# A change to a kernel

A Trainium2 kernel in raw Bass. Each change is traced through the code before it is run; then its result is given, and at the end why.

## The inputs

From the reference program:

~~~python
D_MODEL = 1024
BATCH = 1
SEQ = 512
DEPTH = 1
CHUNK = 64
SGU_BLOCK = 128
D_A = 1024
A_GROUPS = 8
A_GROUP_DIM = D_A // A_GROUPS
D_B = 1024
POOL_WINDOWS = (2, 4, 8, 16)
B_GROUPS = len(POOL_WINDOWS)
B_GROUP_DIM = D_B // B_GROUPS
D_C = 1024
CONV_WIDTH = 3
N_BRANCH = 3
SPLIT_SIZES = (D_A, D_A, D_A, D_B, D_B, D_C, D_C, D_C, D_C, N_BRANCH * D_MODEL)
N_IN = sum(SPLIT_SIZES)
SPLIT_OFFSETS = tuple(int(o) for o in np.cumsum(SPLIT_SIZES)[:-1])
RMS_EPS = 1e-6
LN_EPS = 1e-5
DEPTH_2 = 2
N_EVEN = (DEPTH_2 + 1) // 2
N_ODD = DEPTH_2 // 2
EPS = 1e-6
W_A = 1024
S5_GROUP = 16
S5_GROUPS = W_A // S5_GROUP
S5_STATE = 64
S5_DT_MIN = 1e-3
S5_DT_MAX = 1e-1
W_B = 1024
CONV_K = 31
EV_INNER = W_A + W_B
EV_IN = 2 * W_A + 3 * W_B
GLA_HEADS = 4
GLA_DV = 2048
GLA_DK = GLA_DV // 2
GLA_HK = GLA_DK // GLA_HEADS
GLA_HV = GLA_DV // GLA_HEADS
GLA_LOWRANK = 16
GLA_TAU = 16.0
GLA_CHUNK = 64
OD_IN = 2 * GLA_DK + 2 * GLA_DV + GLA_LOWRANK
_drawn_inputs = setup_inputs
def setup_inputs(seed=0):
    out = dict(first_inputs(seed))
    for name, value in second_inputs(seed + 1).items():
        if name != "x":
            out[name + "_2"] = value
    return out
def setup_inputs(seed=0):
    import zlib
    import numpy as np
    out = dict(_drawn_inputs(seed))
    spreads = {}
    factors = {'sgu_ln_g': 4.017,
     'sgu_ln_b': 8.0,
     'sgu_b': 3.22,
     'pool_b': 8.0,
     'conv_b': 8.0,
     's5_lambda_re_2': 200.0,
     's5_b_glu_2': 8.0,
     'conv_ln_b_2': 3.204,
     's5_lambda_im_2': 28.376,
     's5_log_dt_2': 30.528,
     's5_b_re_2': 38.88,
     's5_b_im_2': 39.656,
     's5_c_re_2': 39.024,
     's5_c_im_2': 38.84}
    for name, (base, spread) in spreads.items():
        noise = np.random.default_rng([zlib.crc32(name.encode()), seed]).standard_normal(out[name].shape)
        drawn = base * np.exp(spread * noise) if base else spread * noise
        out[name] = __import__('jax').numpy.asarray(drawn.astype(out[name].dtype))
    for name, factor in factors.items():
        out[name] = (out[name] * factor).astype(out[name].dtype)
    return out
~~~

## The kernel

This version passes the check below. Parts that the changes do not touch are left out, as marked.

~~~python
from contextlib import ExitStack
import numpy as np
import concourse.bass as bass
from concourse import mybir
F32 = mybir.dt.float32
F32R = mybir.dt.float32r
U32 = mybir.dt.uint32
ALU = mybir.AluOpType
ACT = mybir.ActivationFunctionType
P = 128
SEQ = 512
D = 1024
KT = D // P
TT = SEQ // P
NC = 512
# ... lines 16 to 20 left out
CONV_K = 31
CPAD = CONV_K - 1
# ... lines 23 to 42 left out
VEC = {n: i for i, n in enumerate(
    ["norm_g", "pool_b", "pool_scale", "conv_w0", "conv_w1", "conv_w2", "conv_b", "norm_pre0", "norm_pre1",
     "b_glu", "conv_b_2", "ln_g2", "ln_b2", "b_pw", "gla_norm_g"])}
# ... lines 46 to 48 left out
def _add(name, chunks=0, side=0, a=0, d=0, lo=None):
    JOBS.append((name, chunks, side, a, d, lo))
def _section(name, a=0, d=0, chunks=4):
    for u in range(2):
        _add(f"{name}.{u}", chunks, 0, a, d)
_add("params", side=1, a=5)
_add("h_t.0", side=4, lo=("h", 4))
_add("h_t.1", side=4, lo=("h", 8))
_section("a_v", a=4)
_add("c_t", side=1, a=8)
_section("a_u", a=4)
_section("a_z", a=4)
for _i in range(4):
    _add(f"w_t.{_i}", side=1, a=2, d=2)
_add("sgu_t", side=1, a=2)
_section("g0", a=4)
for _i in range(2):
    _add(f"k.{_i}", side=1, a=4)
for _i in range(2):
    _add(f"sgu.{_i}", side=1, d=4)
# ... lines 69 to 71 left out
for _i in range(2):
    _add(f"pool.{_i}", side=1, d=4)
# ... lines 74 to 82 left out
_add("u_t.0", side=4, lo=("h", 20))
_add("u_t.1", side=4, lo=("h", 24))
_add("b_vg.0", 4, 0, 4)
_add("b_vg.1", 4, 0, 4)
_section("a_in", a=4)
for _u in range(2):
    _add(f"s5_t.{_u}", side=1, a=4)
for _i in range(4):
    _add(f"s5_z.{_i}", side=1, a=4)
_add("b_vg.2", 4, 0, 4)
_add("b_vg.3", 4, 0, 4)
_section("a_z2", a=4)
_section("b_z2", a=4)
for _i in range(2):
    _add(f"s5_y.{_i}", side=4, a=4)
for _i in range(2):
    _add(f"y_t.{_i}", side=4, a=4)
_section("glu", a=4)
# ... lines 101 to 107 stand in the diff
_add("u2_t.1", side=4, lo=("h", 48))
_add("lr", a=1)
NAMES = [j[0] for j in JOBS]
def _sum(column, upto):
    return sum(j[column] for j in JOBS[:upto])
def chunks_before(name):
    return _sum(1, NAMES.index(name))
def used_after(name):
    return _sum(1, NAMES.index(name) + 1)
def side_after(name, k=0):
    i = NAMES.index(name)
    return _sum(2, i) + (k if k else JOBS[i][2])
def act_after(name, k=0):
    i = NAMES.index(name)
    return _sum(3, i) + (k if k else JOBS[i][3])
# ... lines 123 to 127 left out
PAIRED = {chunks_before(f"b_vg.{i}") + q for i in range(4) for q in range(4)}
def transfers(n, since=0):
    return sum(2 if m in PAIRED else 1 for m in range(n % RING, n + 1, RING) if m >= since)
SUM_FROM, SUM_TO = chunks_before("a_in.0"), chunks_before("ev_b.0")
# ... lines 132 to 142 left out
    before = 16 * transfers(N_STATIC - RING) + 32
# ... lines 144 to 149 left out
        self.eng, self.sem, self.n, self.base = eng, sem, 0, 0
# ... lines 151 to 154 left out
    def wait(self, n=None):
        self.eng.wait_ge(self.sem, self.base + (self.n if n is None else n))
def three_branch_s5_gla_kernel(nc, a, out):
    ctx = ExitStack()
    with ctx:
        def sem(name):
            return ctx.enter_context(nc.semaphore(name))
# ... lines 162 to 167 left out
        for name, size in (("WR", 16384), ("WH", 16384), ("WL", 16384), ("HH", 16384), ("HL", 16384),
                           ("YH", 16384), ("YL", 16384), ("R1", 17344), ("R2", 16384), ("R3", 16384),
# ... lines 170 to 178 left out
        HH = put("HH", "HH", [KT, SEQ], F32R)
        HL = put("HL", "HL", [KT, SEQ], F32R)
        YH = put("YH", "YH", [KT, SEQ], F32R)
        YL = put("YL", "YL", [KT, SEQ], F32R)
# ... lines 183 to 187 left out
        CH = put("CH", "R1", [KT, PPAD + SEQ])
        U = put("U", "R2", [KT, SEQ])
        X = put("X", "R3", [TT, D])
        WIN = put("WIN", "R3", [3, PPAD + SEQ])
        M = put("M", "R4", [KT, SEQ])
        XN1 = put("XN1", "R4", [TT, D])
        G = put("G", "R5", [KT, SEQ])
# ... lines 195 to 203 left out
        GRE = put("GRE", "YH", [PAIRS, 5, S5_GROUP])
        GNI = put("GNI", "YH", [PAIRS, 5, S5_GROUP], skip=10240)
        TM = put("TM", "YH", [PAIRS, 64], skip=20480)
        CRAW = put("CRAW", "YH", [8, 3, 64], skip=20480)
        KS = put("KS", "YH", [PAIRS // 2, T4, S5_GROUP], skip=28672)
# ... lines 209 to 221 left out
        STAT = put("STAT", "SMALL", [4, 4], skip=272)
        BNA = put("BNA", "SMALL", [4, 2], skip=336)
        EPS = put("EPS", "SMALL", [2], skip=368)
        BNS = put("BNS", "R6", [TT, 2, 6])
        CP = put("CP", "R1", [KT, CPAD + SEQ])
        UT = put("UT", "R2", [PAIRS, NCH])
        YA = put("YA", "R2", [KT, SEQ])
# ... lines 229 to 233 left out
        AZ = put("AZ", "R4", [KT, SEQ])
        BZ = put("BZ", "R5", [KT, SEQ])
        XN2 = put("XN2", "R5", [TT, D])
        MU = put("MU", "R6", [SEQ])
        RS = put("RS", "R6", [SEQ])
# ... lines 239 to 241 left out
        SQ = put("SQ", "R3", [KT, SEQ])
# ... lines 243 to 248 left out
        S = put("S", "YH", [2, PAIRS, NCH])
# ... lines 250 to 255 left out
        LWR = put("LWR", "R4", [KT, LOWRANK], skip=8192)
        LWH = put("LWH", "R4", [KT, P], F32R)
        LWL = put("LWL", "R4", [KT, P], F32R, skip=4096)
# ... lines 259 to 274 left out
        OH = put("OH", "YH", [4, SEQ], F32R)
        OL = put("OL", "YH", [4, SEQ], F32R, skip=8192)
# ... lines 277 to 281 left out
        def bank(name, m):
            return PS[:, 4 * (NAMES.index(name) % 2) + m, :]
# ... lines 284 to 288 left out
        w_hi, w_lo, weights_used = sem("w_hi"), sem("w_lo"), sem("weights_used")
        w_neg, w_summed = sem("w_neg"), [sem(f"w_summed{i}") for i in range(RING)]
        banks_act, banks_dve, side_done = sem("banks_act"), sem("banks_dve"), sem("side_done")
        act_seq, dve_seq, pool_seq = sem("act_seq"), sem("dve_seq"), sem("pool_seq")
        h_hi, h_lo, y_hi, y_lo = sem("h_hi"), sem("h_lo"), sem("y_hi"), sem("y_lo")
# ... lines 294 to 298 left out
        x_in = [sem(f"x_in{t}") for t in range(TT)]
        zeroed, lagged, tiles_done = sem("zeroed"), sem("lagged"), sem("tiles_done")
        consts = sem("consts")
        sq0, std0, xn0 = sem("sq0"), sem("std0"), sem("xn0")
        v_std, v_done = sem("v_std"), sem("v_done")
        m_acc, sq_used, ke_done = sem("m_acc"), sem("sq_used"), sem("ke_done")
        lam_exp, lam_ang, lam_sin, lam_den, lam_rec = (sem(n) for n in (
            "lam_exp", "lam_ang", "lam_sin", "lam_den", "lam_rec"))
        pool_g, pool_w, pool_t = sem("pool_g"), sem("pool_w"), sem("pool_t")
        pool_rep = sem("pool_rep")
        sgw_masked = sem("sgw_masked")
        tmp_free = sem("tmp_free")
        ya_ready, d_ready, yb_ready, pads = sem("ya_ready"), sem("d_ready"), sem("yb_ready"), sem("pads")
        cpads = sem("cpads")
        x1_done, xn1, sq1, std1, sq2, std2 = (sem(n) for n in (
# ... lines 314 to 321 stand in the diff
        gu_in = sem("gu_in")
        e_abs, g_scan, e_q, e_ke, e_d, dec_in, qd_done, kx_done, qx_done = (sem(n) for n in (
            "e_abs", "g_scan", "e_q", "e_ke", "e_d", "dec_in", "qd_done", "kx_done", "qx_done"))
        lr_out, g_out, kt_out, sc_out, d_out, o_out, ot_out = (sem(n) for n in (
            "lr_out", "g_out", "kt_out", "sc_out", "d_out", "o_out", "ot_out"))
        qk_copied, v_copied, r_copied, kt_copied = (sem(n) for n in (
            "qk_copied", "v_copied", "r_copied", "kt_copied"))
        g_read, ats_copied, on_done, y2_add = (sem(n) for n in (
            "g_read", "ats_copied", "on_done", "y2_add"))
        o_sq, o_std, o_f, o_hi, o_lo, rr_in, st_done = (sem(n) for n in (
            "o_sq", "o_std", "o_f", "o_hi", "o_lo", "rr_in", "st_done"))
        y2_zero = sem("y2_zero")
        sq5, std5, fin, fin_out, prow1_in = sem("sq5"), sem("std5"), sem("fin"), sem("fin_out"), sem("prow1_in")
        halves_done, y2_half, yg_done = sem("halves_done"), sem("y2_half"), sem("yg_done")
        def col(name, kt, n=1):
            c = 8 * VEC[name] + kt
            return PRM[:, c:c + n]
# ... lines 339 to 351 left out
        def _(sp):
# ... lines 353 to 355 left out
            rows = [("pool_b", 1), ("pool_scale", 1), ("conv_w", 3), ("conv_b", 1), ("norm_pre_2", 2), ("s5_b_glu_2", 1),
                    ("conv_b_2", 1), ("conv_ln_g_2", 1), ("conv_ln_b_2", 1), ("conv_b_pw_2", 1)]
            r0 = 8
            for name, n in rows:
# ... lines 360 to 385 left out
            def unit(name, src, col0, cols=NC):
                for q in range(4):
                    chunk(chunks_before(name) + q, src[q * 2 * P:(q + 1) * 2 * P, col0:col0 + cols])
            def vg_unit(i):
                unit(f"b_vg.{i}", ev_in, EV_IN["b_val"] + 256 * i, D + 256)
            def section(name, src, col0, rows=D):
                n0 = chunks_before(name + ".0")
                per = rows // (2 * P)
                if n0 < RING or summed(n0 + 4) or summed(n0 - 4):
                    for u in range(2):
                        if u and n0 < RING:
                            c_tables()
                        for q in range(per):
                            chunk(n0 + u * per + q, src[q * 2 * P:(q + 1) * 2 * P, col0 + u * NC:col0 + (u + 1) * NC])
                    return
                with sp.Fori(0, 2) as u:
                    for q in range(per):
                        slot = q % RING
                        sp.wait_ge(w_lo, u * per + (n0 + q - RING + 1))
                        sp.dma_start(WR[:, slot, :, :],
                                     src[q * 2 * P:(q + 1) * 2 * P, bass.ds(u * NC + col0, NC)]
                                     .rearrange("(k p) n -> p k n", p=P)).then_inc(w_loaded[slot], 16)
# ... lines 408 to 411 left out
            for m in (d_wt[:, 0], d_wt[:, 1], d_g[:, 0], d_g[:, 1], d_tm):
                for g in range(2):
                    rows, cols = slice(64 * g, 64 * g + 64), slice(64 - 64 * g, P - 64 * g)
                    sp.dma_start(m[rows, :, cols],
                                 TMP[rows, 0, 0:64].unsqueeze(1).to_broadcast([64, PAIRS, 64])).then_inc(zeros_out, 16)
# ... lines 417 to 421 left out
            sp.wait_ge(banks_act, act_after("w_t.3"))
# ... lines 423 to 469 left out
            unit("glu.0", a["s5_w_glu_2"][0], 0)
# ... lines 471 to 473 left out
            unit("glu.1", a["s5_w_glu_2"][0], NC)
            ev_out = a["ev_w_out_2"][0]
            section("ev_a", ev_out[0:D, :], 0)
            sp.wait_ge(sq_used, KT)
            sp.dma_start(X1[:, :, :], tokens(d_x1)).then_inc(x1_in, 16)
            sp.wait_ge(ya_gated, 8)
# ... lines 480 to 493 left out
            def in_rows(q, col, width):
                return od_in[q * 2 * P:(q + 1) * 2 * P, bass.ds(col, width)]
# ... lines 496 to 527 left out
        def _(pool):
# ... lines 529 to 531 left out
            pool.memset(EPS[:, 0:1], RMS_EPS).then_inc(consts, 1)
            pool.memset(EPS[:, 1:2], LN_EPS).then_inc(consts, 1)
# ... lines 534 to 566 left out
            pool.wait_ge(banks_act, act_after("params"))
# ... lines 568 to 630 left out
            pool.wait_ge(banks_act, act_after("c_t"))
# ... lines 632 to 656 left out
            pool.memset(CP[:, :, 0:CPAD], 0.0).then_inc(cpads, 1)
# ... lines 658 to 680 left out
            summands = {"a_in": ev_in[:, EV_IN["a_in"]:],
                        "a_z2": ev_in[:, EV_IN["a_z2"]:], "b_z2": ev_in[:, EV_IN["b_z2"]:], "glu": a["s5_w_glu_2"][0],
                        "ev_a": ev_out[0:D, :], "pw": a["conv_w_pw_2"][0]}
            def add_weights(job):
                name, u = job.split(".")
                for q in range(4):
                    n = chunks_before(job) + q
# ... lines 688 to 698 left out
            for job in UNITS:
                if summed(chunks_before(job)):
                    add_weights(job)
            pool.wait_ge(sq_used, KT)
            pool.wait_ge(z_norm, KT)
# ... lines 704 to 718 left out
        def _(act):
# ... lines 720 to 725 left out
            def split(count=4):
                for n in range(state["chunk"], min(state["chunk"] + count, N_STATIC)):
                    act.wait_ge(w_loaded[n % RING], 16 * transfers(n))
                    if n >= RING:
                        act.wait_ge(weights_used, n - RING + 1)
                    act.activation(WH[:, n % RING, :, :], WR[:, n % RING, :, :], ACT.Copy).then_inc(w_hi, 1)
                    if summed(n):
                        act.activation(WL[:, n % RING, :, :], WR[:, n % RING, :, :], ACT.Copy, scale=-1.0).then_inc(w_neg, 1)
                state["chunk"] = min(state["chunk"] + count, N_STATIC)
            def rms_tile(x, t, junk, sq, std):
                act.activation(junk, x, ACT.Square, accum_out=STAT[:, 0, t:t + 1]).then_inc(sq, 1)
                act.wait_ge(sq, t + 1)
                act.activation(STAT[:, 1, t:t + 1], STAT[:, 0, t:t + 1], ACT.Sqrt, scale=1.0 / D, bias=EPS[:, 0:1]).then_inc(std, 1)
            def load_sqrt():
                act.activation(BNA[:, 0, 0:1], EPS[:, 0:1], ACT.Sqrt)
            def turned(job, kt0, vec):
                for m in range(4):
                    act.wait_ge(side_done, side_after(job, m + 1))
                    act.activation(HH[:, kt0 + m, :], bank(job, m), ACT.Copy, scale=col(vec, kt0 + m)).then_inc(h_hi, 1)
            def hsplit(n, j0, count, value):
                for j in range(j0, j0 + count):
                    act.wait_ge(w_loaded[j % RING], value)
                    act.wait_ge(weights_used, n + (j - RING + 1))
                    act.activation(WH[:, j % RING, :, :], WR[:, j % RING, :, :], ACT.Copy).then_inc(w_hi, 1)
# ... lines 750 to 757 left out
            def value_gate(i):
                evac(f"b_vg.{i}", [CP[:, 2 * i + m, CPAD:] for m in range(2)], ACT.Copy)
# ... lines 760 to 768 left out
            def y_halves(ready, count, src, kts):
                for kt in kts:
                    act.wait_ge(ready, count(kt))
                    act.activation(YH[:, kt, :], src(kt), ACT.Copy).then_inc(y_hi, 1)
# ... lines 773 to 778 left out
            for i, n in enumerate((116, 128, 120)):
                act.activation(PRM[:, 128 * i:128 * i + n], bank("params", i)[:, 0:n], ACT.Copy).then_inc(banks_act, 1)
            act.activation(LS[:, 0:3, :].rearrange("p i r -> p (i r)"), bank("params", 3)[:, 0:96], ACT.Copy).then_inc(banks_act, 1)
            act.activation(DCOL[:, :], bank("params", 3)[:, 96:P], ACT.Copy).then_inc(banks_act, 1)
            act.wait_ge(banks_act, act_after("params"))
# ... lines 784 to 804 left out
            for i, (lags, sign) in enumerate(((GRE, 1.0), (GNI, -1.0))):
                for m in range(2):
                    for g in range(2):
                        half = slice(64 * g, 64 * g + 64)
                        src = bank("c_t", 2 * (i ^ g) + m).rearrange("p (r g q) -> p r g q", g=2, q=S5_GROUP)
                        act.activation(lags[half, 16 * m:16 * m + 16, 0, :], src[half, :, g, :], ACT.Copy, scale=sign).then_inc(banks_act, 1)
# ... lines 811 to 815 left out
            act.activation(STAT[:, 2, :], BNA[:, :, 1], ACT.Sqrt, bias=EPS[:, 1:2]).then_inc(v_std, 1)
            split()
            act.wait_ge(zeros_out, 16 * 10)
            via_tmp("a_z.0", ACT.Silu)
            split()
            via_tmp("a_z.1", ACT.Silu)
            act.wait_ge(pool_t, 1)
            for i in range(4):
                act.wait_ge(side_done, side_after(f"w_t.{i}"))
                for ri in range(2):
                    act.activation(WTS[0:64, ri, 8 * i:8 * i + 8, :],
                                   bank(f"w_t.{i}", 2 * ri)[0:64, :].rearrange("p (r n) -> p r n", r=8),
                                   ACT.Copy).then_inc(banks_act, 1)
            for m in range(2):
                if not m:
                    act.wait_ge(side_done, side_after("sgu_t"))
                act.activation(SGWT[:, 4 * m:4 * m + 4, :], bank("sgu_t", m).rearrange("p (g i) -> p g i", g=4),
                               ACT.Copy).then_inc(banks_act, 1)
# ... lines 834 to 838 left out
            for i in range(2):
# ... lines 840 to 842 left out
                for m in range(4):
                    half, r0 = slice(64 * (m % 2), 64 * (m % 2) + 64), 8 * (m // 2)
                    act.activation(KS[half, r0:r0 + 8, :, :], bank(f"k.{i}", m)[half, :].rearrange("p (r l q) -> p r l q", r=8, l=T4),
                                   ACT.Copy).then_inc(banks_act, 1)
# ... lines 847 to 850 left out
            evac("b_p.0", [CH[:, m, PPAD:] for m in range(4)], ACT.Copy)
            split()
            evac("b_p.1", [CH[:, 4 + m, PPAD:] for m in range(4)], ACT.Copy)
# ... lines 854 to 857 left out
            evac("b_z.0", [CH[:, m, PPAD:] for m in range(4)], ACT.Silu)
            split()
            evac("b_z.1", [CH[:, 4 + m, PPAD:] for m in range(4)], ACT.Silu)
# ... lines 861 to 869 left out
            evac("c_h.0", [CH[:, m, PPAD:] for m in range(4)], ACT.Copy)
            split()
            evac("c_h.1", [CH[:, 4 + m, PPAD:] for m in range(4)], ACT.Copy)
# ... lines 873 to 886 left out
            via_tmp("c_z.0", ACT.Silu)
            y_halves(tmp_free, lambda kt: 8 + kt + 1, lambda kt: U[:, kt, :], range(4))
            split()
            via_tmp("c_z.1", ACT.Silu)
# ... lines 891 to 893 left out
            for u in range(2):
                for kt in range(4 * u, 4 * u + 4):
                    act.wait_ge(m_acc, 8 + kt + 1)
                    act.activation(HH[:, kt, :], M[:, kt, :], ACT.Copy).then_inc(h_hi, 1)
                split()
            load_sqrt()
            act.wait_ge(h_lo, 16)
# ... lines 901 to 916 left out
            for u in range(2):
# ... lines 918 to 921 left out
                for j in range(T4):
                    act.activation(AS[:, u, :, j, :], bank(f"a_in.{u}", j).rearrange("p (g q) -> p g q", q=S5_GROUP),
                                   ACT.Copy).then_inc(banks_act, 1)
            for u in range(2):
                evac(f"s5_t.{u}", [UT[:, 16 * u + 4 * m:16 * u + 4 * m + 4, :].rearrange("p r c -> p (r c)")
                                   for m in range(4)], ACT.Copy)
            for i in range(4):
                act.wait_ge(side_done, side_after(f"s5_z.{i}"))
                for m in range(4):
                    r0 = 8 * i + 4 * (m % 2)
                    act.activation(S[:, m // 2, r0:r0 + 4, 1:NCH],
                                   bank(f"s5_z.{i}", m).rearrange("p (r c) -> p r c", c=NCH)[:, :, 0:NCH - 1],
                                   ACT.Copy).then_inc(banks_act, 1)
# ... lines 935 to 940 left out
            evac("a_z2.0", [AZ[:, m, :] for m in range(4)], ACT.Silu)
            split()
            evac("a_z2.1", [AZ[:, 4 + m, :] for m in range(4)], ACT.Silu)
# ... lines 944 to 946 left out
            evac("b_z2.0", [BZ[:, m, :] for m in range(4)], ACT.Silu)
            for m in range(4):
                act.wait_ge(side_done, side_after("s5_y.0", m + 1))
                act.activation(BZ[:, 4 + m, :], bank("b_z2.1", m), ACT.Silu).then_inc(banks_act, 1)
# ... lines 951 to 957 left out
            for i in range(2):
                for m in range(4):
                    act.wait_ge(side_done, side_after(f"y_t.{i}", m + 1))
                    src = bank(f"y_t.{i}", m).rearrange("p (t c) -> p t c", t=T4)
                    act.activation(YH[:, 4 * i + m, :].rearrange("p (c t) -> p t c", t=T4), src, ACT.Copy).then_inc(y_hi, 1)
                    act.activation(YA[:, 4 * i + m, :].rearrange("p (c t) -> p t c", t=T4), src, ACT.Copy).then_inc(banks_act, 1)
            def ya_halves(kts):
                for kt in kts:
                    act.wait_ge(tmp_free, 24 + kt + 1)
                    act.activation(HH[:, kt, :], YA[:, kt, :], ACT.Copy).then_inc(h_hi, 1)
            split()
            via_tmp("glu.0", ACT.Sigmoid, GLUV, bias=lambda m: col("b_glu", m))
            split()
            ya_halves(range(4))
            via_tmp("glu.1", ACT.Sigmoid, GLUV, bias=lambda m: col("b_glu", 4 + m))
            ya_halves(range(4, 8))
            split()
            act.wait_ge(h_lo, 32)
            evac("ev_a.0", [YO[:, m, 0:NC] for m in range(4)], ACT.Copy)
# ... lines 977 to 992 stand in the diff
                    split()
                for m in range(4):
                    kt = 4 * u + m
                    act.wait_ge(banks_dve, dve_after(f"pw.{u}", m + 1))
                    act.activation(HH[:, kt, :], BZ[:, kt, :], ACT.Copy).then_inc(h_hi, 1)
            split()
            load_sqrt()
            act.wait_ge(h_lo, 40)
            w0 = 16 * transfers(N_STATIC - RING) + 32
            for t in range(TT):
                act.wait_ge(banks_dve, dve_after("ev_b.1", t + 1))
                rms_tile(YO[:, t, :], t, XN2[:, t, :], sq3, std3)
                if t == TT - 1:
                    hsplit(N_STATIC, 0, 1, w0)
# ... lines 1007 to 1015 left out
            act.activation(LWH[:, :, 0:LOWRANK], LWR[:, :, :], ACT.Copy).then_inc(lw_hi, 1)
            act.wait_ge(gla_consts, 1)
            act.wait_ge(lr_out, 1)
            act.activation(LR[0:LOWRANK, :], PS[0:LOWRANK, 0, :], ACT.Copy).then_inc(banks_act, 1)
            A, B = [PS[:, m, :] for m in range(4)], [PS[:, 4 + m, :] for m in range(4)]
            def qk_out(n, banks):
                act.wait_ge(weights_used, n)
                for m in range(4):
                    act.activation(QK[:, m, :], banks[m], ACT.Copy).then_inc(qk_copied, 1)
            qk_out(N_STATIC + 4, B)
            junk = [KE[:, 0, :], KE[:, 1, :], QD[:, 0, :], QD[:, 1, :]]
            def head(h, last):
# ... lines 1028 to 1033 left out
                for m in range(2):
                    seq.wait(m + 1)
                    seq.inc(act.activation(ET[:, m, :], ET[:, m, :], ACT.Exp, scale=-1.0))
                for m in range(2):
                    seq.wait(m + 3)
                    act.activation(ET[:, m, :], ET[:, m, :], ACT.Ln, bias=1.0).then_inc(e_abs, 1)
                act.wait_ge(g_scan, h * 2 + 1)
                act.activation(ET[:, :, :], BC[:, :, :], ACT.Exp, scale=1.0 / GLA_TAU).then_inc(e_q, 1)
                act.activation(DEC[:, :, :], BC[:, :, :].rearrange("p k (c t) -> p k c t", t=CHUNK)[:, :, :, CHUNK - 1],
                               ACT.Exp, scale=1.0 / GLA_TAU).then_inc(dec_in, 1)
                act.wait_ge(qd_done, h + 1)
                act.activation(ET[:, :, :], BC[:, :, :], ACT.Exp, scale=-1.0 / GLA_TAU).then_inc(e_ke, 1)
                act.wait_ge(g_scan, h * 2 + 2)
                act.wait_ge(ke_done, h + 1)
                act.activation(ET[:, :, :], KX[:, :, :], ACT.Exp, scale=1.0 / GLA_TAU).then_inc(e_d, 1)
                hsplit(n, R_AT, 4, loaded(h, R_AT))
                act.wait_ge(weights_used, n + 4)
                for m in range(4):
                    act.activation(V2[:, m, :], A[m], ACT.Copy).then_inc(v_copied, 1)
                seq.inc(act.activation(STAT[:, 2, 0:1], EPS[:, 0:1], ACT.Silu))
                hsplit(n, QK_AT, 3, loaded(h, QK_AT, last))
                act.wait_ge(weights_used, n + 8)
                for m in range(4):
                    act.activation(RR[:, m, :], B[m], ACT.Silu).then_inc(r_copied, 1)
                act.wait_ge(kt_out, h + 1)
                for m in range(2):
                    act.activation(KTK[:, 2 * m:2 * m + 2, :, :].rearrange("p t k n -> p (t k n)"),
                                   A[m], ACT.Copy).then_inc(kt_copied, 1)
                seq.wait(5)
                seq.inc(act.activation(STAT[:, 2, 0:1], EPS[:, 0:1], ACT.Sqrt))
# ... lines 1064 to 1068 left out
                act.activation(STAT[:, 1, :], STAT[:, 0, :], ACT.Sqrt, scale=1.0 / HV, bias=EPS[:, 0:1]).then_inc(o_std, 1)
                if not last:
                    hsplit(n, out_at(last), 2, loaded(h, out_at(last)))
                for m in range(4):
                    act.wait_ge(o_f, h * 4 + (m + 1))
                    act.activation(OH[:, m, :], RR[:, m, :], ACT.Copy).then_inc(o_hi, 1)
# ... lines 1075 to 1080 left out
            for t in range(TT):
                for u in range(2):
# ... lines 1083 to 1085 left out
                    if u == 0:
                        act.wait_ge(sq5, 3 * t + 1)
                        act.activation(STAT[:, 1, t:t + 1], STAT[:, 0, t:t + 1], ACT.Copy, scale=1.0 / D, bias=RMS_EPS).then_inc(sq5, 1)
                act.wait_ge(sq5, 3 * t + 3)
                act.activation(STAT[:, 0, t:t + 1], STAT[:, 2, t:t + 1], ACT.Sqrt, scale=1.0 / D,
                               bias=STAT[:, 1, t:t + 1]).then_inc(std5, 1)
        @block.vector
        def _(dve):
            seq = Order(dve, dve_seq)
            state = {"chunk": 0, "via": 0}
            def split(count=4):
                for n in range(state["chunk"], min(state["chunk"] + count, N_STATIC)):
                    if summed(n):
                        continue
                    s = n % RING
                    dve.wait_ge(w_hi, n + 1)
                    dve.tensor_tensor(WL[:, s, :, :], WR[:, s, :, :], WH[:, s, :, :].bitcast(F32),
                                      ALU.subtract).then_inc(w_lo, SUM_TO - SUM_FROM + 1 if n == SUM_TO else 1)
                state["chunk"] = min(state["chunk"] + count, N_STATIC)
# ... lines 1105 to 1115 left out
            def turned(job, kt0, vec, version):
                for m in range(4):
                    kt = kt0 + m
                    dve.wait_ge(h_hi, 8 * version + kt + 1)
                    dve.scalar_tensor_tensor(HL[:, kt, :], bank(job, m), col(vec, kt), HH[:, kt, :].bitcast(F32),
                                             ALU.mult, ALU.subtract).then_inc(h_lo, 1)
# ... lines 1122 to 1127 left out
            def y_low(version, src, kts):
                for kt in kts:
                    dve.wait_ge(y_hi, 8 * version + kt + 1)
                    dve.tensor_tensor(YL[:, kt, :], src(kt), YH[:, kt, :].bitcast(F32), ALU.subtract).then_inc(y_lo, 1)
            def h_low(version, src, kts):
                for kt in kts:
                    dve.wait_ge(h_hi, 8 * version + kt + 1)
                    dve.tensor_tensor(HL[:, kt, :], src(kt), HH[:, kt, :].bitcast(F32), ALU.subtract).then_inc(h_lo, 1)
            def times_tmp(dsts, src=TMP):
                for i, (job, m, d) in enumerate(dsts):
                    dve.wait_ge(banks_act, act_after(job, m + 1))
                    dve.tensor_tensor(d, d, src[:, state["via"] % 2, :], ALU.mult).then_inc(tmp_free, 1)
                    state["via"] += 1
            def gate_value(i):
                times_tmp([(f"b_vg.{i}", 2 + m, CP[:, 2 * i + m, CPAD:]) for m in range(2)], GATEV)
# ... lines 1143 to 1146 left out
            dve.wait_ge(banks_act, act_after("params"))
# ... lines 1148 to 1156 left out
            for t in range(TT):
                dve.wait_ge(banks_act, act_after("a_v.1", t + 1))
# ... lines 1159 to 1188 left out
            for i in range(2):
                dve.wait_ge(banks_act, act_after(f"k.{i}"))
# ... lines 1191 to 1215 left out
            y_low(0, lambda kt: U[:, kt, :], range(8))
# ... lines 1217 to 1220 left out
            def windows(k):
                w = POOL_WINDOWS[k]
                for kt in (2 * k, 2 * k + 1):
                    dve.wait_ge(banks_act, act_after(f"b_p.{kt // 4}", kt % 4 + 1))
# ... lines 1225 to 1253 left out
            for i in range(2):
                done(f"pool.{i}")
                for m in range(4):
# ... lines 1257 to 1259 left out
                    dve.tensor_scalar(TMP[:, m % 2, :], bank(f"pool.{i}", m), col("pool_b", kt), col("pool_scale", kt),
                                      ALU.add, ALU.mult).then_inc(banks_dve, 1)
                    dve.wait_ge(banks_dve, dve_after(f"pool.{i}", m + 1))
                    if m == 0:
                        dve.wait_ge(banks_act, act_after(f"b_z.{i}"))
                    dve.tensor_tensor(CH[:, kt, PPAD:], CH[:, kt, PPAD:], TMP[:, m % 2, :], ALU.mult).then_inc(yb_ready, 1)
            dve.wait_ge(yb_ready, 8)
            y_low(1, lambda kt: CH[:, kt, PPAD:], range(8))
# ... lines 1268 to 1283 left out
            dve.wait_ge(banks_act, act_after("g1.1"))
# ... lines 1285 to 1288 left out
            for u in range(2):
                split()
                done(f"c_c.{u}")
                dve.wait_ge(banks_act, act_after(f"c_h.{u}"))
# ... lines 1293 to 1296 left out
                for m in range(4):
                    kt = 4 * u + m
                    dve.wait_ge(banks_dve, dve_after(f"c_c.{u}", m + 1))
                    seq.inc(dve.tensor_scalar(U[:, kt, :], CH[:, kt, PPAD:], col("conv_w2", kt), col("conv_b", kt), ALU.mult, ALU.add))
                for k, s in ((1, 1), (0, 2)):
                    first = seq.n - 3
                    for m in range(4):
                        kt = 4 * u + m
                        seq.wait(first + m)
                        seq.inc(dve.scalar_tensor_tensor(U[:, kt, :], CH[:, kt, PPAD - s:PPAD - s + SEQ], col(f"conv_w{k}", kt),
# ... lines 1307 to 1317 left out
            for u in range(2):
                dve.wait_ge(banks_dve, dve_after(f"c_b.{u}"))
                times_tmp([(f"c_z.{u}", m, U[:, 4 * u + m, :]) for m in range(4)])
                y_low(2, lambda kt: U[:, kt, :], range(4 * u, 4 * u + 4))
                split()
            dve.wait_ge(banks_act, act_after("g2.1"))
# ... lines 1324 to 1355 left out
            def taps():
                for kt0 in range(0, KT, 2):
# ... lines 1358 to 1362 left out
            def recurrence():
# ... lines 1364 to 1367 left out
                dve.wait_ge(banks_act, act_after("s5_z.3"))
# ... lines 1369 to 1421 left out
            def convolve(n):
                for kt, k, s in todo[conv["i"]:conv["i"] + n]:
                    w = PRM[:, 8 * (VEC_CONV + k) + kt:8 * (VEC_CONV + k) + kt + 1]
                    if k == 0:
                        dve.wait_ge(tmp_free, 18 + 2 * (kt // 2))
                        if kt >= 2:
                            dve.wait_ge(conv_done, kt - 1)
                        conv[s] = seq.inc(dve.tensor_scalar(TMP[:, s, :], CP[:, kt, 0:SEQ], w, col("conv_b_2", kt), ALU.mult, ALU.add))
                    else:
                        seq.wait(conv[s])
                        last = k == CONV_K - 1
                        o = dve.scalar_tensor_tensor(CP[:, kt, CPAD:] if last else TMP[:, s, :], CP[:, kt, k:k + SEQ], w,
                                                     TMP[:, s, :], ALU.mult, ALU.add)
                        if last:
                            o.then_inc(conv_done, 1)
                        else:
                            conv[s] = seq.inc(o)
                    conv["i"] += 1
            dve.wait_ge(m_acc, 16)
            def recur(states, us):
                while us > 0:
# ... lines 1443 to 1449 stand in the diff
            recur(s5, 21.0)
# ... lines 1451 to 1457 stand in the diff
                    dve.wait_ge(banks_act, act_after(f"y_t.{i}", m + 1))
                    dve.wait_ge(y_hi, 24 + kt + 1)
                    dve.tensor_tensor(YL[:, kt, :], YA[:, kt, :], YH[:, kt, :].bitcast(F32), ALU.subtract).then_inc(y_lo, 1)
                    convolve(1)
# ... lines 1462 to 1472 stand in the diff
            convolve(len(todo))
            split(SUM_TO - state["chunk"])
            done("mean")
            dve.wait_ge(conv_done, 8)
            for kt in range(KT):
                o = dve.tensor_tensor(CP[:, kt, CPAD:], CP[:, kt, CPAD:], bank("mean", 0), ALU.subtract)
# ... lines 1479 to 1491 stand in the diff
                done(f"pw.{u}")
                if u == 0:
                    dve.wait_ge(banks_act, act_after("b_z2.1"))
                for m in range(4):
                    kt = 4 * u + m
                    dve.scalar_tensor_tensor(BZ[:, kt, :], bank(f"pw.{u}", m), col("b_pw", kt), BZ[:, kt, :],
                                             ALU.add, ALU.mult).then_inc(banks_dve, 1)
                h_low(4, lambda kt: BZ[:, kt, :], range(4 * u, 4 * u + 4))
            split(3)
            dve.wait_ge(ya_gated, 8)
            dve.memset(LWH[:, :, :].bitcast(F32), 0.0).then_inc(lw_zero, 1)
            dve.memset(LWL[:, :, :].bitcast(F32), 0.0).then_inc(lw_zero, 1)
            dve.wait_ge(banks_act, act_after("ev_a.1"))
            done("ev_b.0")
            for t in range(TT):
# ... lines 1507 to 1539 left out
            def head(h, last):
# ... lines 1541 to 1583 left out
                def scale_rr(m):
                    dve.tensor_scalar(RR[:, m, :], RR[:, m, :], col("gla_norm_g", m), None, ALU.mult).then_inc(rr_in, 1)
# ... lines 1586 to 1663 left out
        def _(pe):
            state = {"n": 0}
            def free(name):
                i = NAMES.index(name)
                if i < 2:
                    return
                prev = JOBS[i - 2]
                if _sum(3, i - 1):
                    pe.wait_ge(banks_act, _sum(3, i - 1))
                if _sum(4, i - 1):
                    pe.wait_ge(banks_dve, _sum(4, i - 1))
                if prev[5]:
                    pe.wait_ge(h_lo if prev[5][0] == "h" else y_lo, prev[5][1])
# ... lines 1677 to 1682 left out
            def unit(n0, out_banks, acts, kt_ready, rows, tok=None, slot0=0, per=4, chunks=None, bank_ready=None,
                     by_tile=False):
                if by_tile:
                    for m in range(4):
                        for q in range(4):
                            if m == 0:
                                low_ready(n0 + q)
                            for kk in range(2):
                                kt = 2 * q + kk
                                if m == 0:
                                    kt_ready(kt)
                                for i, (wi, ai) in enumerate(halves):
                                    mm = pe.matmul(out_banks[m], tok(acts(kt)[ai], m), (WH, WL)[wi][:, q, kk, :],
                                                   start=(kt == 0 and i == 0), stop=(kt == KT - 1 and i == 2))
                            if m == 3:
                                mm.then_inc(weights_used, 1)
                            elif q == 3:
                                mm.then_inc(tiles_done, 1)
                    return
                for q in chunks or range(per):
                    s = (slot0 + q) % RING
                    low_ready(n0 + q)
                    for kk in range(2):
                        kt = 2 * q + kk
                        kt_ready(kt)
                        for m in range(4):
                            if bank_ready and kt == 0:
                                bank_ready(m)
                            for i, (wi, ai) in enumerate(halves):
                                w, x = (WH, WL)[wi], acts(kt)[ai]
                                if rows:
                                    st, mv = tok(x, m), w[:, s, kk, :]
                                else:
                                    st, mv = w[:, s, kk, m * P:(m + 1) * P], x
                                mm = pe.matmul(out_banks[m], st, mv, start=(kt == 0 and i == 0), stop=(kt == 2 * per - 1 and i == 2))
                    mm.then_inc(weights_used, 1)
# ... lines 1719 to 1724 left out
            def ready(s, version):
                return lambda kt: pe.wait_ge(s, 8 * version + min(kt, 7) + 1)
            H, Y = acts_of(HH, HL), acts_of(YH, YL)
            def section(name, acts, r, rows=False, tok=tile, per=4, units=(0, 1), by_tile=False):
                for u in units:
                    job = f"{name}.{u}"
                    free(job)
                    unit(chunks_before(job), [bank(job, m) for m in range(4)], acts, r if u == 0 else (lambda kt: None),
                         rows, tok, per=per, by_tile=by_tile and u == 1)
            def turn(job, srcs):
                free(job)
# ... lines 1736 to 1741 left out
            def turn_tokens(job, x, s):
                for i in range(2):
                    free(f"{job}.{i}")
                for t in range(TT):
                    pe.wait_ge(s, t + 1)
                    for kt in range(KT):
# ... lines 1748 to 1759 left out
            section("a_v", H, ready(h_lo, 0), rows=True)
            pe.wait_ge(c_in, 16 * 3)
            free("c_t")
# ... lines 1763 to 1767 left out
            section("a_u", H, ready(h_lo, 0))
            section("a_z", H, ready(h_lo, 0))
            pe.wait_ge(pool_w, 1)
            for i in range(4):
                free(f"w_t.{i}")
# ... lines 1773 to 1781 left out
            free("sgu_t")
# ... lines 1783 to 1785 left out
            section("g0", H, ready(h_lo, 0))
            pe.wait_ge(pool_g, 1)
            pe.wait_ge(pool_rep, 2)
            for i in range(2):
                free(f"k.{i}")
# ... lines 1791 to 1801 left out
            for i in range(2):
                free(f"sgu.{i}")
                if i == 0:
                    pe.wait_ge(banks_act, act_after("sgu_t"))
# ... lines 1806 to 1811 left out
            section("b_p", H, ready(h_lo, 0))
            section("w_a", Y, ready(y_lo, 0))
            section("b_z", H, ready(h_lo, 0))
            pe.wait_ge(pw_in, 16)
            for i in range(2):
                free(f"pool.{i}")
# ... lines 1818 to 1825 left out
            section("g1", H, ready(h_lo, 0))
            section("c_h", H, ready(h_lo, 0))
            section("w_b", Y, ready(y_lo, 1))
            section("c_c", H, ready(h_lo, 0))
            section("g2", H, ready(h_lo, 0))
            section("c_b", H, ready(h_lo, 0))
            section("c_z", H, ready(h_lo, 0))
            section("w_c", Y, ready(y_lo, 2))
            section("w_out", H, ready(h_lo, 1), rows=True, by_tile=True)
            turn_tokens("u_t", XN1, xn1)
            section("b_vg", H, ready(h_lo, 2), units=(0, 1))
            section("a_in", H, ready(h_lo, 2), rows=True, tok=strided)
            for u in range(2):
                pe.wait_ge(banks_act, act_after(f"a_in.{u}"))
                free(f"s5_t.{u}")
# ... lines 1841 to 1847 left out
            for i in range(4):
                free(f"s5_z.{i}")
                pe.wait_ge(banks_act, act_after("s5_t.0" if i < 2 else "s5_t.1"))
# ... lines 1851 to 1856 left out
            section("b_vg", H, ready(h_lo, 2), units=(2, 3))
            section("a_z2", H, ready(h_lo, 2))
            section("b_z2", H, ready(h_lo, 2))
            for i in range(2):
                free(f"s5_y.{i}")
# ... lines 1862 to 1866 left out
                    o = bank(f"s5_y.{i}", r // 4)[:, (r % 4) * P:(r % 4 + 1) * P]
                    pe.matmul(o, UT[:, pr, :], T6[i][:, r, :], start=True, stop=False)
                    pe.matmul(o, S[:, 0, pr, :], VT[i][:, 0, r, :], start=False, stop=False)
                    mm = pe.matmul(o, S[:, 1, pr, :], VT[i][:, 1, r, :], start=False, stop=True)
                    if r % 4 == 3:
                        mm.then_inc(side_done, 1)
            for i in range(2):
                turn(f"y_t.{i}", [[(YT[:, t, (4 * i + m) * P:(4 * i + m + 1) * P],
                                    lambda m=m: pe.wait_ge(banks_act, act_after(f"s5_y.{i}", m + 1))) for t in range(T4)]
                                  for m in range(4)])
            section("glu", Y, ready(y_lo, 3))
            section("ev_a", H, ready(h_lo, 3), rows=True, units=(0,))
            pe.wait_ge(ones_in, 1)
            pe.wait_ge(conv_done, 8)
            free("mean")
# ... lines 1882 to 1893 stand in the diff
            A, B = [PS[:, m, :] for m in range(4)], [PS[:, 4 + m, :] for m in range(4)]
            nowait = lambda kt: None
            unit(N_STATIC, B, H, ready(h_lo, 5), False, chunks=(0, 1, 2),
                 bank_ready=lambda m: pe.wait_ge(h_lo, 40 + m + 1))
            pe.wait_ge(lw_lo, 1)
            pe.wait_ge(h_lo, 48)
            for kt in range(KT):
                for i, (wi, ai) in enumerate(halves):
                    mm = pe.matmul(A[0], (LWH, LWL)[wi][:, kt, :], (HH, HL)[ai][:, kt, :],
                                   start=(kt == 0 and i == 0), stop=(kt == KT - 1 and i == 2))
            mm.then_inc(lr_out, 1)
            unit(N_STATIC, B, H, nowait, False, chunks=(3,))
            pe.wait_ge(banks_act, act_after("lr"))
            def out_by_tile(n0, acts, kt_ready):
                def step(t, u, kt):
# ... lines 1909 to 1923 left out
            def head(h, last):
# ... lines 1925 to 1932 left out
                unit(n + V_AT, A, H, nowait, True, tile, bank_ready=lambda m: pe.wait_ge(y2_add, h * 8 + (4 + m + 1)))
                pe.wait_ge(g_read, h * 2 + 2)
                unit(n + R_AT, B, H, nowait, False)
# ... lines 1936 to 1973 left out
                if not last:
                    pe.wait_ge(st_done, h * HST + HST)
                    unit(n + QK_AT, B, H, nowait, False, chunks=(0, 1))
# ... lines 1977 to 1981 left out
                if not last:
                    unit(n + QK_AT, B, H, nowait, False, chunks=(2, 3))
# ... lines 1984 to 1990 left out
                unit(n + out_at(last), B, O, o_ready, True, tile, slot0=0, per=2, bank_ready=free_b)
                pe.wait_ge(o_f, h * 4 + 4)
                unit(n + (out_at(last) + 2), A, O, nowait, True, tile, slot0=2, per=2)
# ... lines 1994 to 2011 left out
~~~

## The check

Each version is built for the chip and then run in the instruction-level simulator with its race detector on. The run must end, and the outputs must be finite and agree with the reference within bounds. A version can fail by a data race, a semaphore race, a deadlock, NaN or inf, wrong values, a read of memory that it has not written, or a refusal by the build. The simulator fills memory that was never written with NaN and refuses most reads of bytes that still belong to an earlier tile.

## Change 1, to the kernel above

~~~diff
--- before.py
+++ after.py
@@ -101,7 +101,7 @@
 _add("ev_a.0", 4, 0, 4)
 _add("mean", side=1, d=1)
 _add("ev_a.1", 4, 0, 4)
-_add("var", a=1)
+_add("var")
 _section("pw", d=4)
 _section("ev_b", d=4)
 _add("u2_t.0", side=4, lo=("h", 44))
@@ -314,8 +314,8 @@
             "x1_done", "xn1", "sq1", "std1", "sq2", "std2"))
         states, conv_done = sem("states"), sem("conv_done")
         powers, carried, fixed = sem("powers"), sem("carried"), sem("fixed")
-        ya_gated, z_cent, z_sq, z_norm, z_act, ones_in = (sem(n) for n in (
-            "ya_gated", "z_cent", "z_sq", "z_norm", "z_act", "ones_in"))
+        var_read, ya_gated, z_cent, z_sq, z_norm, z_act, ones_in = (sem(n) for n in (
+            "var_read", "ya_gated", "z_cent", "z_sq", "z_norm", "z_act", "ones_in"))
         sq3, std3, x2_done, sq4, std4, xn2 = (sem(n) for n in ("sq3", "std3", "x2_done", "sq4", "std4", "xn2"))
         lw_in, lw_zero, lw_hi, lw_lo, gla_consts = (sem(n) for n in (
             "lw_in", "lw_zero", "lw_hi", "lw_lo", "gla_consts"))
@@ -977,16 +977,22 @@
             for kt in range(KT):
                 act.wait_ge(z_cent, kt + 1)
                 act.activation(SQ[:, kt, :], CP[:, kt, CPAD:], ACT.Square).then_inc(z_sq, 1)
-            split()
+            split(1)
+            act.wait_ge(sq_used, KT)
+            act.activation(RS[:, :], bank("var", 0), ACT.Sqrt, bias=EPS[:, 0:1]).then_inc(var_read, 1)
+            def z_silu(kts):
+                for kt in kts:
+                    act.wait_ge(z_norm, kt + 1)
+                    act.activation(CP[:, kt, CPAD:], CP[:, kt, CPAD:], ACT.Silu, scale=col("ln_g2", kt),
+                                   bias=col("ln_b2", kt)).then_inc(z_act, 1)
+                    act.wait_ge(z_act, kt + 1)
+                    act.activation(YH[:, kt, :], CP[:, kt, CPAD:], ACT.Copy).then_inc(y_hi, 1)
+            split(1)
+            z_silu(range(4))
+            split(1)
+            z_silu(range(4, KT))
+            split(1)
             evac("ev_a.1", [YO[:, m, NC:D] for m in range(4)], ACT.Copy)
-            act.wait_ge(sq_used, KT)
-            act.activation(RS[:, :], bank("var", 0), ACT.Sqrt, bias=EPS[:, 0:1]).then_inc(banks_act, 1)
-            for kt in range(KT):
-                act.wait_ge(z_norm, kt + 1)
-                act.activation(CP[:, kt, CPAD:], CP[:, kt, CPAD:], ACT.Silu, scale=col("ln_g2", kt),
-                               bias=col("ln_b2", kt)).then_inc(z_act, 1)
-                act.wait_ge(z_act, kt + 1)
-                act.activation(YH[:, kt, :], CP[:, kt, CPAD:], ACT.Copy).then_inc(y_hi, 1)
             split()
             for u in range(2):
                 if u:
@@ -1443,7 +1449,7 @@
                     us -= next(states, us)
             convolve(28)
             gate_value(1)
-            convolve(78)
+            convolve(92)
             s5 = recurrence()
             recur(s5, 21.0)
             gate_value(2)
@@ -1451,7 +1457,7 @@
             gate_value(3)
             for _ in s5:
                 pass
-            convolve(36)
+            convolve(58)
             for i in range(2):
                 for m in range(4):
                     kt = 4 * i + m
@@ -1462,11 +1468,12 @@
                     dve.tensor_tensor(YA[:, kt, :], YA[:, kt, :], AZ[:, kt, :], ALU.mult).then_inc(ya_gated, 1)
             dve.memset(ONES[:, :], 1.0 / D).then_inc(ones_in, 1)
             seq.wait()
-            convolve(16)
+            convolve(20)
             for u in range(2):
                 if u:
-                    convolve(21)
+                    convolve(10)
                     h_low(3, lambda kt: YA[:, kt, :], range(4))
+                    convolve(10)
                 dve.wait_ge(ya_gated, 4 * u + 4)
                 times_tmp([(f"glu.{u}", m, YA[:, 4 * u + m, :]) for m in range(4)], GLUV)
             h_low(3, lambda kt: YA[:, kt, :], range(4, 8))
@@ -1479,13 +1486,15 @@
                 o.then_inc(z_cent, 1)
             dve.wait_ge(z_cent, 8)
             dve.memset(BNA[:, 0, 0:1], 0.0).then_inc(banks_dve, 1)
-            dve.wait_ge(banks_act, act_after("var"))
+            dve.wait_ge(var_read, 1)
             seq.inc(dve.reciprocal(RS[:, :], RS[:, :]))
             seq.wait()
             dve.wait_ge(z_sq, 8)
-            for kt in range(KT):
-                dve.tensor_tensor(CP[:, kt, CPAD:], CP[:, kt, CPAD:], RS[:, :], ALU.mult).then_inc(z_norm, 1)
-            y_low(4, lambda kt: CP[:, kt, CPAD:], range(8))
+            for kt in range(KT + 2):
+                if kt < KT:
+                    dve.tensor_tensor(CP[:, kt, CPAD:], CP[:, kt, CPAD:], RS[:, :], ALU.mult).then_inc(z_norm, 1)
+                if kt >= 2:
+                    y_low(4, lambda kt: CP[:, kt, CPAD:], [kt - 2])
             for u in range(2):
                 if u:
                     split()
@@ -1882,12 +1891,15 @@
             for kt in range(KT):
                 mm = pe.matmul(bank("mean", 0), ONES[:, :], CP[:, kt, CPAD:], start=(kt == 0), stop=(kt == KT - 1))
             mm.then_inc(side_done, 1)
-            section("ev_a", H, ready(h_lo, 3), rows=True, units=(1,))
+            free("ev_a.1")
+            ev_banks = [bank("ev_a.1", m) for m in range(4)]
+            unit(chunks_before("ev_a.1"), ev_banks, H, lambda kt: None, True, tile, chunks=(0,))
             free("var")
             for kt in range(KT):
                 pe.wait_ge(z_sq, kt + 1)
                 mm = pe.matmul(bank("var", 0), ONES[:, :], SQ[:, kt, :], start=(kt == 0), stop=(kt == KT - 1))
                 mm.then_inc(sq_used, 1)
+            unit(chunks_before("ev_a.1"), ev_banks, H, lambda kt: None, True, tile, chunks=(1, 2, 3))
             section("pw", Y, ready(y_lo, 4))
             section("ev_b", H, ready(h_lo, 4), rows=True, by_tile=True)
             turn_tokens("u2_t", XN2, xn2)
~~~

### Trace

1. The hunks in order.
 - JOBS: `_add("var", a=1)` becomes `_add("var")`. Every later banks_act total falls by one, and no index parity moves.
 - Semaphores: `var_read` is new.
 - ACT: the 4-chunk `split()` after the squares becomes four `split(1)`. The Sqrt of the var bank into RS and the Silu/YH loop move in front of `evac("ev_a.1", ...)`. The Sqrt now increments var_read.
 - DVE: tap counts go 78→92, 36→58, 16→20, and 21→10+10 around `h_low(3, ..., range(4))`.
 - DVE: the reciprocal waits on var_read, and `y_low(4, ...)` is interleaved two tiles behind the z_norm multiplies.
 - PE: ev_a.1 is cut into chunk 0, then var, then chunks 1 to 3.

2. banks_act accounting. One increment left (the Sqrt) and one expected count left (var). ACT issues the four ev_a.1 increments next, so `act_after("ev_a.1")` and all later thresholds match. The only printed use of `act_after("var")` was replaced by `dve.wait_ge(var_read, 1)`. The single increment of var_read comes from ACT, so only one increment can meet that wait.

3. Does dropping a=1 leave the var bank unprotected? Let ev_a.0 be index i; then mean is i+1, ev_a.1 i+2, var i+3, pw.0 i+4, pw.1 i+5. pw.1 shares banks with var. `free("pw.1")` waits for banks_act through var, which now equals the total through ev_a.1. Those increments come from the evacuation, issued after `z_silu(range(4, KT))`, whose `act.wait_ge(z_norm, kt + 1)` needs z_norm 8. DVE issues z_norm only after `dve.wait_ge(var_read, 1)`. So the count reached by pw.1 implies that the Sqrt has finished reading. A semaphore chain orders it, not mere queue order.

4. `free("var")` has mean as its predecessor: banks_act through ev_a.0 and banks_dve including the mean's d=1. The memset that gives that increment follows `dve.wait_ge(z_cent, 8)`, so all eight subtractions have read the mean bank. This closes.

5. PE split of ev_a.1. `chunks=(0,)` is truthy, so `for q in chunks or range(per)` runs q=0: kt 0 and 1, start on kt 0, i 0, no stop. Var then accumulates in bank 0 of the other group of four. Chunks (1, 2, 3) run kt 2..7, with no start, and stop at kt 7 = 2*4-1. Opening a group clears has_written bits only in the output's own 2 KiB bank, as the Trainium skill's PSUM page states. The four open ev_a.1 groups lie in other banks, so their partial sums survive. Slots are q in 0..3 as before, since WR's 16384 bytes hold four 4096-byte chunks. weights_used still rises once per chunk in chunk order. The body of low_ready is left out, but its argument n0+q is unchanged.

6. Removed waits on PE: `section` used `r if u == 0 else (lambda kt: None)`, yet with units=(1,) u is 1, so no kt wait existed. ev_a.0 already waited for h_lo up to 32. The call to `free("ev_a.1")` is kept.

7. Which chunks do the ACT splits hold? Splits must not wait on the unit whose banks are evacuated afterwards, so the one before `evac("ev_a.0")` is ev_a.1, and the changed one is pw.0. The remaining three are pw.1, ev_b.0, ev_b.1, which ends at N_STATIC. Four times one equals the old four.

8. Deadlock on the first `split(1)`? It waits for weights_used of ev_a.1 chunk 0 and for w_loaded of pw.0 chunk 0. PE issues chunk 0 before var. SP loads pw after `sp.wait_ge(sq_used, KT)`. sq_used 8 needs PE's var, which needs z_sq 8, all issued on ACT before this split, and banks_dve from DVE, which needs no later ACT work. SP proceeds, and so does ACT.

9. Second split: ev_a.1 chunk 1 must be consumed. PE is past var and waits only for its weights, whose ACT split was issued earlier. The third and fourth are alike with chunks 2 and 3. None needs the ev_a.1 evacuation.

10. ACT and DVE handshake. DVE at kt=0,1 issues z_norm 1, 2; at kt=2 z_norm 3 then y_low 0 waiting y_hi 33. ACT gives 33 after z_norm 1. At kt=6 DVE issues z_norm 7, then waits y_hi 37, which ACT gives after the third split and z_norm 5. At kt=7: z_norm 8, y_hi 38. At kt=8 and 9: y_hi 39 and 40. DVE always leads by two tiles, so there is no cycle. `free("pw.0")` then needs the evacuation, which follows on ACT.

11. Do YH and YL overwrite glu operands too early? ACT has passed weights_used for ev_a.1 chunks 0 and 1 before the first YH write, and glu was consumed earlier in the same PE order. YL writes wait on y_hi, so they inherit this. DVE's y_low reads CP after YH was made, itself after `act.wait_ge(z_act, kt + 1)`.

12. RS is written after `act.wait_ge(sq_used, KT)`, which implies z_sq and z_cent 8, so DVE is beyond its taps and gates. It uses the same bytes, written before the reciprocal reads them. HH is rewritten only after pw, so the delayed chunks 1 to 3 still read ya halves.

13. Convolution: 8*31 = 248 taps, 62 per pair. The printed calls reach 28, 120, 178, 186 (eight single ones), 206, 226; `convolve(len(todo))` takes the rest. Own-queue waits: pair 1 starts at tap 62 and needs tmp_free 20, given by gate_value(1), issued before the 92. Pair 2 starts at 124, within the 58, needing 22; gate_value(2) and (3) stand before it. Pair 3 starts at 186, needing 24, and conv_done 5 and 6, both issued by tap 185. The count before the gates is 16 (a_z and c_z), so these figures hold. The body of taps is left out; the pair loop header is printed.

14. h_low between two `convolve(10)` waits h_hi 25..28. ACT needs tmp_free 25..28 from glu.0's times_tmp, issued earlier. TMP and GLUV are separate names there, and the tap chains still go through `seq.wait(conv[s])`.

15. Weighing: no fault was met. The riskiest access is PE's pw.1 write over the var bank without its own banks_act count; `act.wait_ge(z_norm, kt + 1)` ahead of the ev_a.1 evacuation closes it. Unseen helper bodies leave a small remainder. The forecast is a pass.

Verdict before the run: it passes the check (chance of passing: 90 in 100).

### Result

The version passed the check. It also gave the right result on a Trainium2 chip.

## Why change 1 passed

A near version failed with a data race:

~~~text
RaceCondition: Single-core race (core 0)
WRITE(WH_50) without proper synchronization with prior op READ(WH_50) which is PE instruction #5087, but this WRITE is only synchronized with PE instructions through #5076.
Prior Instruction I-11283 :  PE Matmult out=[dt.float32@PS_set+3584:[[4096, 128], [1, 512]]] in=[dt.float32r@WH_50_set+1024:[[4096, 128], [1, 512]], dt.float32r@HL_53_set+1408:[[4096, 128], [1, 128]]] start_tensor_calc=False stop_tensor_calc=False tile_size=(128, 128) tile_position=(0, 0) 
[cut]
~~~

From that version to this one:

~~~diff
--- before.py
+++ after.py
@@ -1892,5 +1892,4 @@
                 mm = pe.matmul(bank("mean", 0), ONES[:, :], CP[:, kt, CPAD:], start=(kt == 0), stop=(kt == KT - 1))
             mm.then_inc(side_done, 1)
-            section("ev_a", H, ready(h_lo, 3), rows=True, units=(1,))
             free("ev_a.1")
             ev_banks = [bank("ev_a.1", m) for m in range(4)]
~~~

The easiest break is in PE's work on ev_a.1. Each of its four chunks must run once, because ACT reuses a WH slot on a bare count, `act.wait_ge(weights_used, n - RING + 1)`. Here `free("ev_a.1")`, `chunks=(0,)`, the var matmuls and `chunks=(1, 2, 3)` give exactly four increments of `weights_used`.

The near version kept `section("ev_a", H, ready(h_lo, 3), rows=True, units=(1,))` in front, so PE ran the unit twice and `weights_used` ran four ahead. ACT's wait for the slot was already met by the first pass while the second pass still read WH.

The message fits. `WH_50_set+1024` is slot 1, `HL_53_set+1408` is kt 2, token tile 3, and `PS_set+3584` is bank 7: chunk 1 of a row-wise H unit. The read, #5087, is 11 PE instructions past #5076, the last one the write was ordered with. Likely #5076 is the last var matmul, reached through `act.wait_ge(sq_used, KT)`, and the write is the second `split(1)`.

The rule comes from the code's counting and the message. The var group between the chunks is safe because its start clears bits only in its own bank, as the Trainium skill's PSUM page states.

The trace in hindsight. Steps 5 and 9 decided it: `weights_used` rises once per chunk in chunk order, and each `split(1)` is met by the matching chunk of ev_a.1. The near version breaks exactly that count. Step 3's chain through `var_read` and `z_norm` also holds.

One premise is false: step 7 says that splits must not wait on the unit whose banks are evacuated afterwards. They do: the pw.0 split waits on `weights_used` of ev_a.1, which is evacuated after it, as steps 8 and 9 say. What a split must not need is the evacuation itself. The chunk assignment in step 7 is still right, by counting back from N_STATIC. Recounted: taps 28, 120, 178, 186, 206, 226 of 248; `y_hi` 33 to 40; `tmp_free` 20, 22, 24.

Steps 5 (`low_ready`), 8 (the order in which SP loads pw) and 13 (the body of `taps`) rested partly on left-out lines. The result settles these doubts for the simulator, and the chip run gave the right result.

To carry over. When a unit is split into chunk ranges around other PE work, check that the old call is gone and that the pieces raise the shared use counter once per chunk. A repeated unit lets the count release a weight slot that is still being read.
